# A change to a kernel

A Trainium2 kernel in raw Bass. Each change is traced through the code before it is run; then its result is given, and at the end why.

## The inputs

From the reference program:

~~~python
D_MODEL = 1024
BATCH = 1
SEQ = 256
DEPTH = 2
N_MIXERS = 2
N_HEADS = 16
HEAD_DIM = D_MODEL // N_HEADS
BLOCK_Q = 128
POOL_WINDOWS = (2, 4, 8, 16)
N_POOL_GROUPS = len(POOL_WINDOWS)
POOL_GROUP = D_MODEL // N_POOL_GROUPS
D_FF = 2816
PLE_DIM = 256
EPS = 1e-6
CHUNK = 64
Q_BLOCK = 128
ROPE_THETA = 10000.0
LN_EPS = 1e-5
RMS_EPS = 1e-6
DN_ALPHA = (2 * DEPTH) ** 0.25
DN_BETA = (8 * DEPTH) ** -0.25
N_MLA = (DEPTH + 1) // 2
N_DSA = DEPTH // 2
MLA_HEADS = 8
MLA_NOPE = 128
MLA_ROPE = 64
MLA_V = 128
MLA_Q_RANK = 384
MLA_KV_RANK = 256
MLA_IN = MLA_Q_RANK + MLA_KV_RANK + MLA_ROPE
DSA_HEADS = 8
DSA_HEAD_DIM = D_MODEL // DSA_HEADS
IDX_HEADS = 8
IDX_DIM = 64
DSA_TOPK_MAX = 256
DSA_HD = DSA_HEADS * DSA_HEAD_DIM
DSA_IN = 3 * DSA_HD + IDX_HEADS * IDX_DIM + IDX_DIM + IDX_HEADS
PEER_HEADS = 8
PEER_NKEYS = 128
PEER_EXPERTS = PEER_NKEYS * PEER_NKEYS
PEER_QDIM = 256
PEER_TOPK = 16
PEER_TOK_BLOCK = 128
_drawn_inputs = setup_inputs
def setup_inputs(seed=0):
    out = dict(first_inputs(seed))
    for name, value in second_inputs(seed + 1).items():
        if name != "x":
            out[name + "_2"] = value
    return out
def setup_inputs(seed=0):
    import zlib
    import numpy as np
    out = dict(_drawn_inputs(seed))
    spreads = {}
    factors = {'q_norm': 3.008,
     'k_norm': 3.19,
     'norm_ple': 3.528,
     'mla_q_norm_2': 8.0,
     'mla_kv_norm_2': 8.0}
    for name, (base, spread) in spreads.items():
        noise = np.random.default_rng([zlib.crc32(name.encode()), seed]).standard_normal(out[name].shape)
        drawn = base * np.exp(spread * noise) if base else spread * noise
        out[name] = __import__('jax').numpy.asarray(drawn.astype(out[name].dtype))
    for name, factor in factors.items():
        out[name] = (out[name] * factor).astype(out[name].dtype)
    return out
~~~

## The kernel

This version passes the check below. Parts that the changes do not touch are left out, as marked.

~~~python
import numpy as np
from contextlib import ExitStack, contextmanager
import concourse.bass as bass
from concourse import mybir
F32 = mybir.dt.float32
F32R = mybir.dt.float32r
U32 = mybir.dt.uint32
ALU = mybir.AluOpType
ACT = mybir.ActivationFunctionType
AX_X = mybir.AxisListType.X
P = 128
D = 1024
T = 256
TB = T // P
KD = D // P
DEPTH = 2
D_FF = 2816
FC = D_FF // P
HEADS, HD = 16, 64
WINDOWS = (2, 4, 8, 16)
EPS, LN_EPS = 1e-6, 1e-5
ALPHA = (2 * DEPTH) ** 0.25
Q_RANK, KV_RANK, ROPE = 384, 256, 64
H2 = 8
IDX = 64
KEEP = min(256, T // 4)
NK = 128
K16 = 16
UNIT = 1024
RAW, SPLIT = 6, 4
PAIR = 384
NEG = -1e30
TAKEN = -3e38
TURN = 12
RING = 6
HOT = 4
IDENT, IOTA, HALF, ONE, QG, KG, G_MLA = 0, 128, 256, 257, 258, 259, 260
G_NORM = 265
G_LN = G_NORM + 8 * KD
N_CONST = G_LN + 2 * DEPTH * 2 * KD
ARENA = NK * T
A_Q, A_K, A_V, A_QT, A_KT = 0, 2048, 4096, 6144, 8192
A_STAY, A_LOGW = 10240, 16384
A_LN, A_SOFT = 22528, 25600
A_STICKC = 27136
A_FFN = 24576
A_XN, A_SQ = 28672, 30720
A_POOLC, A_SCALE = 10240, 12288
M_C, M_QR, M_ROT, M_QRT, M_KRD, M_KRT, M_RA, M_RB, M_SM, M_PT, M_ROPE = (
    0, 2048, 3072, 10240, 11264, 11520, 12288, 13312, 16384, 19456, 27136)
S_I, S_IROT, S_IT, S_KID, S_KIT, S_RA, S_RB, S_SM, S_PT, S_QROT, S_KROT, S_IDX, S_ROPE, S_RELU, S_W, S_SEL = (
    12288, 13568, 10240, 11264, 11520, 14592, 16640, 18688, 21760, 24832, 18688, 26880, 27648, 30720,
    31488, 32256)
E_Q, E_SK, E_S = 0, 4096, 28672
X_P0, X_P1, X_CA, X_CB, X_I1, X_I2, X_G = 0, 256, 512, 768, 1024, 1280, 1536
STICK_COLS, ROPE_COLS = PAIR + 2 * P, 768
def unit_plan():
    ffn = 3 * FC
    plan = []
    for i in range(DEPTH):
        plan += [("ffn", ffn)]
        plan += [("qkv", 3 * KD), ("wo", KD)] if i == 0 else [("pool", KD), ("grp", 2)]
        plan += [("ffn", ffn), ("gate", KD), ("ple", 3)]
    plan += [("mla_in", KD), ("mla_qr", 2), ("mla_qn", 3), ("mla_kn", 2), ("mla_v", 2), ("mla_o", KD)]
    plan += [("peer_q", 16), ("down", NK), ("up", NK)]
    plan += [("dsa_in", 4 * KD), ("dsa_o", KD)]
    plan += [("peer_q", 16), ("down", NK), ("up", NK)]
    return plan
SPREAD = 8
PAIRS = 3
POOL_HOT, ACT_HOT = 2, 2
TOPK_STEPS = 14
KEPT_MLA = 3 + 1 + DEPTH + 1
N_UNITS = sum(n for _, n in unit_plan()) + SPLIT
N_UNITS += N_UNITS % RAW
class Tally:
    def __init__(self, eng, start=()):
        self.eng, self.at, self.step, self.i = eng, dict(start), {}, None
    def value(self, sem):
        v = self.at.get(sem.name, 0)
        return v if self.i is None else v + self.step.get(sem.name, 0) * self.i
    def after(self, sem, n=1):
        self.at[sem.name] = self.at.get(sem.name, 0) + n
        return self.value(sem)
    skip = after
    @contextmanager
    def loop(self, turns, steps):
        base = dict(self.at)
        self.step = {s.name: n for s, n in steps}
        with self.eng.Fori(0, turns) as i:
            self.i = i
            yield i
        for name in set(self.at) | set(self.step):
            grew = self.at.get(name, 0) - base.get(name, 0)
            assert grew == self.step.get(name, 0), (name, grew, self.step.get(name, 0))
            self.at[name] = base.get(name, 0) + grew * turns
        self.i, self.step = None, {}
def program(nc, stream, x_in_dram, consts, stickc, poolc, scalec, ropec, lnc, subkeys, out):
    with ExitStack() as ctx:
# ... lines 100 to 102 left out
        arena = ctx.enter_context(nc.sbuf_tensor("arena", [P, ARENA], F32))
        first_hot = ctx.enter_context(nc.sbuf_tensor("first_hot", [P, HOT, 4, NK], F32))
        second_hot = ctx.enter_context(nc.sbuf_tensor("second_hot", [P, HOT, 4, NK], F32))
        raw = ctx.enter_context(nc.sbuf_tensor("raw", [P, RAW, UNIT], F32))
        def in_place(name, shape, offset):
            return nc.alloc_sbuf_tensor_at(name, shape, F32R, offset=offset)
# ... lines 109 to 113 left out
        def sb(name, shape, dt=F32):
            return ctx.enter_context(nc.sbuf_tensor(name, shape, dt))
        def sem(name):
            return ctx.enter_context(nc.semaphore(name))
# ... lines 118 to 120 left out
        zero = sb("zero", [1, P], F32R)
        small = sb("small", [P, 96])
        stats = sb("stats", [P, 48])
        pad = sb("pad", [P, 2048])
        hot = sb("hot", [P, 4, T])
        rank = sb("rank", [P, 112])
        rank_u = sb("rank_u", [P, 80], U32)
        ps = ctx.enter_context(nc.psum_tensor("ps", [P, 8, 512], F32))
# ... lines 129 to 135 left out
        dve_step = sem("dve_step")
        pool_step = sem("pool_step")
        pool_past = sem("pool_past")
        x_ready = sem("x_ready")
        stat_ready = sem("stat_ready")
# ... lines 141 to 180 left out
        hot_ready = sem("hot_ready")
        hot1_done = sem("hot1_done")
        hot2_done = sem("hot2_done")
        hot3_done = sem("hot3_done")
        gates_done = sem("gates_done")
        gates_used = sem("gates_used")
        eh_hi = sem("eh_hi")
        eh_ready = sem("eh_ready")
        out_done = sem("out_done")
        ident = cst[:, IDENT:IDENT + P]
        iota = cst[:, IOTA:IOTA + P]
        def area(at, n):
            return arena[:, at:at + n]
        def tok(at, n):
            return area(at, TB * n).rearrange("p (b n) -> p b n", b=TB)
        def blk(at, n, w=T):
            return area(at, n * w).rearrange("p (k t) -> p k t", k=n)
        def acc(s, n=D):
            return ps[:, 4 * s:4 * s + 4, :].rearrange("p (b h) c -> p b (h c)", b=TB)[:, :, 0:n]
        diag, sq = tok(A_XN, P), tok(A_SQ, D)
        xT = blk(A_XN, KD)
        q_tok, k_tok, v_tok = tok(A_Q, D), tok(A_K, D), tok(A_V, D)
        qT, kT = blk(A_QT, KD), blk(A_KT, KD)
        silu, prod = blk(A_FFN, 2), blk(A_FFN + 2 * T, 2)
        keep = arena[:, :].rearrange("p (c t) -> p c t", t=T)
        stay, logw = blk(A_STAY, HEADS, PAIR), blk(A_LOGW, HEADS, PAIR)
        sigma = tok(A_Q, D)
        ln_g, ln_b = pad[:, 0:D], pad[:, D:2 * D]
        N_PAIRS = HEADS // 2
        near = pad[:, 0:HOT * ACT_HOT * NK].rearrange("p (s n) -> p s n", n=NK)
        block = ctx.enter_context(nc.Block())
        @block.sync
        def _(sp):
            sp.dma_start(x[:, :, :], x_in_dram.rearrange("(b p) d -> p b d", b=TB)).then_inc(x_in, 16)
            for u in range(RAW):
                sp.dma_start(raw[:, u, :], stream[u]).then_inc(landed[u], 16)
            with sp.Fori(1, N_UNITS // RAW) as i:
                for s in range(RAW):
                    sp.wait_ge(unit_used, i * RAW + (s - RAW + 1))
                    sp.dma_start(raw[:, s, :], stream[i * RAW + s]).then_inc(landed[s], 16)
            sp.wait_ge(x_ready, TB * (4 * DEPTH + 2 * DEPTH))
            sp.dma_start(out.rearrange("(b p) d -> p b d", b=TB), x[:, :, :]).then_inc(out_done, 16)
            sp.wait_ge(out_done, 16)
        @block.gpsimd
        def _(pool):
            t = Tally(pool)
            pool.dma_start(cst[:, :], consts).then_inc(consts_in, 16)
            pool.wait_ge(consts_in, 16)
            def power(src, dst, n):
                pool.wait_ge(var_ready, t.after(var_ready))
                pool.tensor_tensor(small[:, dst:dst + n], small[:, src:src + n],
                                   cst[:, HALF:HALF + 1].broadcast_to([P, n]), ALU.pow).then_inc(rstd_ready, 1)
            def norm():
                for b in range(TB):
                    power(b, 16 + b, 1)
            def x_changed():
                pool.wait_ge(x_ready, t.after(x_ready, TB))
            def stick_breaking():
                m = area(A_STICKC, PAIR).unsqueeze(1).broadcast_to([P, 2, PAIR])
                soft = blk(A_SOFT, 4, PAIR)
                for p in range(N_PAIRS):
                    pool.wait_ge(soft_done, t.after(soft_done))
                    pool.tensor_tensor(stay[:, 2 * p:2 * p + 2, :], soft[:, 2 * (p % 2):2 * (p % 2) + 2, :], m,
                                       ALU.mult).then_inc(stay_ready, 1)
                for p in range(N_PAIRS):
                    pool.wait_ge(w_exp, t.after(w_exp))
                    w = logw[:, 2 * p:2 * p + 2, :]
                    pool.tensor_tensor(w, w, m, ALU.mult).then_inc(w_ready, 1)
# ... lines 249 to 256 left out
                    pool.dma_start(area(A_SCALE, D), scalec).then_inc(pool_in, 16)
                if i == 0:
                    power(32, 64, 32)
                    power(32, 64, 32)
                    pool.wait_ge(stick_in, t.after(stick_in, 16))
                    stick_breaking()
                x_changed()
                norm()
                x_changed()
                norm()
                x_changed()
            for i in range(DEPTH):
                at = M_ROPE if i == 0 else S_ROPE
                pool.dma_start(area(at, ROPE_COLS), ropec).then_inc(rope_in, 16)
                pool.dma_start(pad[:, :], lnc[2 * i]).then_inc(ln_in, 16)
                if i == 0:
                    power(0, 16, 4)
                norm()
                x_changed()
                pool.dma_start(area(E_SK, 2048), subkeys[i]).then_inc(subkeys_in, 16)
                pool.wait_ge(hot_ready, t.after(hot_ready, 3))
                def one_hots(q, s):
                    first = small[:, 80 + 4 * s:80 + 4 * s + POOL_HOT]
                    pool.tensor_copy(first, hot[:, 0, bass.ds(q * 4, POOL_HOT)]).then_inc(pool_step, 1)
                    pool.wait_ge(pool_step, t.after(pool_step))
                    pool.sem_inc(pool_past, 1)
                    for j in range(POOL_HOT):
                        ins = pool.tensor_scalar(first_hot[:, s, j, :], iota, first[:, j:j + 1], None, ALU.is_equal)
                    ins.then_inc(hot1_done, 1)
                for s in range(HOT):
                    one_hots(s, s)
                with t.loop(T // (4 * HOT) - 1, [(gates_done, HOT), (pool_step, HOT)]) as n:
                    for s in range(HOT):
                        pool.wait_ge(gates_done, t.after(gates_done))
                        one_hots(n * HOT + (HOT + s), s)
                t.skip(gates_done, HOT)
                pool.wait_ge(gates_used, t.after(gates_used, T // 4))
                pool.dma_start(pad[:, :], lnc[2 * i + 1]).then_inc(ln_in, 16)
                norm()
                x_changed()
        @block.scalar
        def _(act):
            t = Tally(act, {unit_used.name: -SPLIT})
            units = [0]
            def step(ins):
                ins.then_inc(act_step, 1)
                act.wait_ge(act_step, t.after(act_step))
            def split(n=1):
                for _ in range(n):
                    u = units[0]
                    units[0] += 1
                    act.wait_ge(landed[u % RAW], t.after(landed[u % RAW], 16))
                    free = t.after(unit_used)
                    if u >= SPLIT:
                        act.wait_ge(unit_used, free)
                    act.activation(w_hi[:, u % SPLIT, :], raw[:, u % RAW, :], ACT.Copy).then_inc(hi_done, 1)
            def unit_steps(n):
                return [(landed[s], 16 * n // RAW) for s in range(RAW)] + [(unit_used, n)]
            def looped_split(turns, n):
                with t.loop(turns, unit_steps(n)):
                    split(n)
            def squares(pending=0, first=False):
                for b in range(TB):
                    if first:
                        act.wait_ge(x_in, 16)
                    else:
                        act.wait_ge(x_ready, t.after(x_ready))
                    act.activation(sq[:, b, :], x[:, b, :], ACT.Square,
                                   accum_out=small[:, 8 + b:9 + b]).then_inc(stat_ready, 1)
                    if b < pending:
                        split()
            def turned_high(gain=None, banks=4):
                for b in range(banks):
                    act.wait_ge(turned, t.after(turned))
                    if gain is None:
                        ins = act.activation(act_hi[:, 2 * b:2 * b + 2, :], ps[:, 4 + b, :], ACT.Copy)
                    else:
                        for k in (2 * b, 2 * b + 1):
                            ins = act.activation(act_hi[:, k, :], ps[:, 4 + b, (k % 2) * T:(k % 2) * T + T],
                                                 ACT.Copy, scale=cst[:, gain + k:gain + k + 1])
                    ins.then_inc(turned_hi, 1)
            def turned_ln(n):
                for b in range(4):
                    act.wait_ge(turned, t.after(turned))
                    for k in (2 * b, 2 * b + 1):
                        g = G_LN + 2 * KD * n + k
                        ins = act.activation(xT[:, k, :], ps[:, 4 + b, (k % 2) * T:(k % 2) * T + T], ACT.Identity,
                                             scale=cst[:, g:g + 1], bias=cst[:, g + KD:g + KD + 1])
                    step(ins)
                    act.activation(act_hi[:, 2 * b:2 * b + 2, :], xT[:, 2 * b:2 * b + 2, :],
                                   ACT.Copy).then_inc(turned_hi, 1)
            def keep_turned(dst, banks, gain=1.0):
                for n, b in enumerate(banks):
                    act.wait_ge(turned, t.after(turned))
                    act.activation(dst[:, 512 * n:512 * n + 512], ps[:, b, :], ACT.Copy,
                                   scale=gain).then_inc(turned_kept, 1)
            def product_done():
                act.wait_ge(unit_used, t.value(unit_used))
            def keep_acc(dst, s, n=D, func=ACT.Copy):
                product_done()
                for b in range(TB):
                    ins = act.activation(dst[:, b, :], acc(s, n)[:, b, :], func)
                ins.then_inc(acc_kept, 1)
            def norm(g, pending=0, first=False):
                squares(pending, first)
                turned_high(G_NORM + KD * g)
            def ffn():
                def chunk(s, units_after=1):
                    act.wait_ge(unit_used, t.value(unit_used) + units_after)
                    act.activation(silu[:, s, :], ps[:, 4 + s, 0:T], ACT.Silu).then_inc(silu_done, 1)
                    split()
                    act.wait_ge(h_ready, t.after(h_ready))
                    act.activation(h_hi[:, s, :], prod[:, s, :], ACT.Copy).then_inc(h_hi_ready, 1)
                    split(2)
# ... lines 371 to 375 left out
            def stick_breaking():
                ln = blk(A_LN, 8, PAIR)
                for g in range(0, N_PAIRS, 4):
# ... lines 379 to 384 left out
                    for p in range(g, g + 4):
                        m = ln[:, 2 * (p % 4):2 * (p % 4) + 2, :]
                        act.activation(m, m, ACT.Ln, bias=cst[:, ONE:ONE + 1]).then_inc(ln_done, 1)
                for p in range(N_PAIRS + 1):
                    if p < N_PAIRS:
# ... lines 390 to 394 left out
            def heads_high(k, bank):
                act.wait_ge(o_done, t.after(o_done))
                act.activation(act_hi[:, k, :], ps[:, bank, 0:T], ACT.Copy).then_inc(o_hi, 1)
# ... lines 398 to 412 left out
            def layer_norm():
                for b in range(TB):
                    act.wait_ge(mean_ready, t.after(mean_ready))
                    act.activation(sq[:, b, :], x[:, b, :], ACT.Square,
                                   bias=small[:, 12 + b:13 + b],
                                   accum_out=small[:, 10 + b:11 + b]).then_inc(stat_ready, 1)
            for i in range(DEPTH):
                if i == 0:
# ... lines 421 to 451 left out
            for i in range(DEPTH):
# ... lines 453 to 496 left out
                else:
# ... lines 498 to 511 left out
                    for h in range(H2):
                        act.wait_ge(i_done, t.after(i_done))
                        if h >= 2:
                            act.wait_ge(relu_used, t.after(relu_used))
                        act.activation(relu[:, h % 2, :], ps[:, 4 + h % 4, 0:PAIR], ACT.Relu).then_inc(relu_done, 1)
                    t.skip(relu_used, 2)
                    attention(S_SM, S_PT)
                split(KD)
# ... lines 520 to 528 left out
                def activate(c, j):
                    act.wait_ge(unit_used, t.value(unit_used) + 1)
                    act.activation(keep[:, bass.ds(c, 1), :].rearrange("p a t -> p (a t)"),
                                   ps[:, 4 + j % 4, 0:T], ACT.Gelu).then_inc(work_kept, 1)
                    split()
                turn = PAIRS * SPREAD
                with t.loop(NK // turn, [(scores_taken, PAIRS)] + unit_steps(turn)) as n:
                    for j in range(turn):
                        if j == turn - 1:
                            act.wait_ge(scores_taken, t.after(scores_taken, PAIRS))
                        activate(n * turn + j, j)
                act.wait_ge(scores_taken, t.after(scores_taken))
                for j in range(SPREAD):
                    activate(NK - SPREAD + j, j)
                    if j == SPREAD - 3:
                        act.wait_ge(best_ready, t.after(best_ready))
                        act.activation(pad[:, X_G:X_G + T], pad[:, X_G:X_G + T], ACT.Exp).then_inc(gates_exp, 1)
                act.wait_ge(turned, t.after(turned))
                act.activation(hot[:, 0:2, :].rearrange("p a t -> p (a t)"), ps[:, 4, :], ACT.Copy).then_inc(hot_ready, 1)
                act.wait_ge(turned, t.after(turned))
                act.activation(hot[:, 2, :], ps[:, 5, 0:T], ACT.Copy).then_inc(hot_ready, 1)
                act.activation(hot[:, 3, :], ps[:, 5, 0:T], ACT.Copy, scale=-1.0).then_inc(hot_ready, 1)
                act.wait_ge(hot_ready, t.after(hot_ready, 3))
                def one_hots(q, s):
                    for j in range(ACT_HOT):
                        d = near[:, ACT_HOT * s + j, :]
                        ins = act.activation(d, iota, ACT.Abs, bias=hot[:, 1, bass.ds(q * 4 + (4 - ACT_HOT + j), 1)],
                                             scale=-1.0)
                    step(ins)
                    for j in range(ACT_HOT):
                        at = q * 4 + (4 - ACT_HOT + j)
                        ins = act.activation(second_hot[:, s, 4 - ACT_HOT + j, :], near[:, ACT_HOT * s + j, :], ACT.Relu,
                                             bias=hot[:, 2, bass.ds(at, 1)], scale=hot[:, 3, bass.ds(at, 1)])
                    ins.then_inc(hot3_done, 1)
                for s in range(HOT):
                    one_hots(s, s)
                with t.loop(T // (4 * HOT) - 1, [(gates_done, HOT), (act_step, HOT)]) as n:
                    for s in range(HOT):
                        act.wait_ge(gates_done, t.after(gates_done))
                        one_hots(n * HOT + (HOT + s), s)
                t.skip(gates_done, HOT)
                act.wait_ge(gates_used, t.after(gates_used, T // 4))
                def chunk_high(c, j):
                    act.activation(act_hi[:, j, :], keep[:, bass.ds(c, 1), :].rearrange("p a t -> p (a t)"),
                                   ACT.Copy).then_inc(eh_hi, 1)
                for j in range(RING):
                    chunk_high(j, j)
                with t.loop(NK // TURN, unit_steps(TURN)) as n:
                    for j in range(TURN):
                        split()
                        chunk_high(n * TURN + (RING + j), j % RING)
                for j in range(NK % TURN - RING):
                    split()
                    chunk_high(NK - NK % TURN + RING + j, j % RING)
# ... lines 583 to 585 left out
        def _(dve):
            t = Tally(dve)
            units = [0]
            def step(ins):
                ins.then_inc(dve_step, 1)
                dve.wait_ge(dve_step, t.after(dve_step))
            def split(n=1):
                for _ in range(n):
                    u = units[0]
                    units[0] += 1
                    dve.wait_ge(hi_done, t.after(hi_done))
                    dve.tensor_tensor(w_lo[:, u % RAW, :], raw[:, u % RAW, :],
                                      w_hi[:, u % SPLIT, :].bitcast(F32), ALU.subtract).then_inc(lo_done, 1)
            def product_done(pending=0):
                dve.wait_ge(unit_used, t.at[hi_done.name] + pending - SPLIT)
            def variance(b, at, eps):
                dve.wait_ge(stat_ready, t.after(stat_ready))
                dve.tensor_scalar(small[:, b:b + 1], small[:, at + b:at + b + 1], 1.0 / D, eps, ALU.mult,
                                  ALU.add).then_inc(var_ready, 1)
            def turned_low(gain=None):
                for b in range(4):
                    dve.wait_ge(turned_hi, t.after(turned_hi))
                    if gain is None:
                        ins = dve.tensor_tensor(act_lo[:, 2 * b:2 * b + 2, :].rearrange("p k t -> p (k t)"),
                                                ps[:, 4 + b, :],
                                                act_hi[:, 2 * b:2 * b + 2, :].rearrange("p k t -> p (k t)").bitcast(F32),
                                                ALU.subtract)
                    else:
                        for k in (2 * b, 2 * b + 1):
                            ins = low_with_gain(k, ps[:, 4 + b, (k % 2) * T:(k % 2) * T + T], gain)
                    ins.then_inc(act_ready, 1)
            def low_with_gain(k, src, gain):
                return dve.scalar_tensor_tensor(act_lo[:, k, :], src, cst[:, gain + k:gain + k + 1],
                                                act_hi[:, k, :].bitcast(F32), ALU.mult, ALU.subtract)
            def turned_ln():
                for b in range(4):
                    dve.wait_ge(turned_hi, t.after(turned_hi))
                    dve.tensor_tensor(act_lo[:, 2 * b:2 * b + 2, :], xT[:, 2 * b:2 * b + 2, :],
                                      act_hi[:, 2 * b:2 * b + 2, :].bitcast(F32), ALU.subtract).then_inc(act_ready, 1)
            def norm(g, pending=0, late=0):
                for b in range(TB):
                    variance(b, 8, EPS)
                    if b == 0 and pending == 1:
                        split()
                    dve.wait_ge(rstd_ready, t.after(rstd_ready))
                    dve.tensor_scalar(diag[:, b, :], ident, small[:, 16 + b:17 + b], None,
                                      ALU.mult).then_inc(rows_ready, 1)
                    if b < pending and pending > 1:
                        split()
                split(max(0, pending - TB) + late)
                turned_low(G_NORM + KD * g)
            def ffn():
                def chunk(s, units_after=2):
                    dve.wait_ge(silu_done, t.after(silu_done))
                    dve.tensor_tensor(prod[:, s, :], silu[:, s, :], ps[:, 4 + s, T:2 * T],
                                      ALU.mult).then_inc(h_ready, 1)
                    split()
                    dve.wait_ge(h_hi_ready, t.after(h_hi_ready))
                    dve.tensor_tensor(h_lo[:, s, :], prod[:, s, :], h_hi[:, s, :].bitcast(F32),
                                      ALU.subtract).then_inc(h_lo_ready, 1)
                    split(units_after)
# ... lines 647 to 652 left out
                for b in range(TB):
                    dve.scalar_tensor_tensor(x[:, b, :], acc(0)[:, b, :], 0.5, x[:, b, :], ALU.mult,
                                             ALU.add).then_inc(x_ready, 1)
            def head_norm(rows, scale, eps):
                dve.wait_ge(acc_kept, t.after(acc_kept))
                flat = rows.rearrange("p b n -> p (b n)")
# ... lines 659 to 670 left out
            def heads_low(k, bank):
                dve.wait_ge(o_hi, t.after(o_hi))
                dve.tensor_tensor(act_lo[:, k, :], ps[:, bank, 0:T], act_hi[:, k, :].bitcast(F32),
                                  ALU.subtract).then_inc(act_ready, 1)
# ... lines 675 to 696 left out
            def rope(dst, src, ra, rb, at, half):
# ... lines 698 to 708 left out
                return dve.tensor_tensor(dst[:, :, :, half:2 * half], a2, b2, ALU.add)
            def heads_of(at, h, d, row=None, off=0):
                row = row or h * d
                return tok(at, row)[:, :, off:off + h * d].rearrange("p b (h d) -> p b h d", h=h)
            def attention(sm_at, mask, scale):
                sm = blk(sm_at, H2, PAIR)
                parts = ((0, P), (P, PAIR))
# ... lines 716 to 751 left out
            def finish_x():
                dve.wait_ge(ln_in, t.after(ln_in, 16))
                for b in range(TB):
                    xb = x[:, b, :]
                    step(dve.tensor_tensor(xb, xb, ln_g, ALU.mult))
                    dve.tensor_tensor(xb, xb, ln_b, ALU.add).then_inc(x_ready, 1)
# ... lines 758 to 792 left out
            for i in range(DEPTH):
# ... lines 794 to 893 left out
                def take(n):
                    dve.tensor_copy(p0, arena[:, bass.ds(n * T + E_S, T)]).then_inc(scores_taken, 1)
                    dve.wait_ge(scores_taken, t.after(scores_taken))
                def first8(n):
                    for f in range(2):
                        ins = dve.max(val[:, 16 * f:16 * f + 8], p0[:, NK * f:NK * f + NK])
                    step(ins)
                def first8_at(n):
                    for f in range(2):
                        v, row = val[:, 16 * f:16 * f + 8], slice(NK * f, NK * f + NK)
                        dve.max_index(idx_u[:, 16 * f:16 * f + 8], v, p0[:, row])
                        ins = dve.match_replace(p1[:, row], v, p0[:, row], TAKEN)
                    step(ins)
                def second8(n):
                    for f in range(2):
                        ins = dve.max(val[:, 16 * f + 8:16 * f + 16], p1[:, NK * f:NK * f + NK])
                    step(ins)
                def second8_at(n):
                    for f in range(2):
                        v, row = val[:, 16 * f + 8:16 * f + 16], slice(NK * f, NK * f + NK)
                        ins = dve.max_index(idx_u[:, 16 * f + 8:16 * f + 16], v, p1[:, row])
                    step(ins)
                    step(dve.tensor_tensor(grid(ca), col16(val[:, 0:16]), row16(val[:, 16:32]), ALU.add))
                def best8(n):
                    step(dve.max(best[:, 0:8], ca))
                    dve.tensor_copy(idx_f, idx_u)
                    dve.max_index(pos[:, 0:8], best[:, 0:8], ca)
                    step(dve.match_replace(cb, best[:, 0:8], ca, TAKEN))
                def best16(n):
                    step(dve.max(best[:, 8:16], cb))
                    dve.tensor_copy(pad[:, bass.ds(n * K16 + X_G, K16)], best)
                    step(dve.max_index(pos[:, 8:16], best[:, 8:16], cb))
                    dve.tensor_scalar(ab_u[:, 0:16], pos, 4, None, ALU.logical_shift_right)
                    step(dve.tensor_scalar(ab_u[:, 16:32], pos, 15, None, ALU.bitwise_and))
                    step(dve.tensor_copy(ab_f, ab_u))
                def decode(n):
                    step(dve.tensor_tensor(eq, i16.unsqueeze(1).broadcast_to([P, 2 * K16, K16]),
                                           ab_f.unsqueeze(2).broadcast_to([P, 2 * K16, K16]), ALU.is_equal))
                    for f in range(2):
                        half = eq[:, K16 * f:K16 * f + K16, :]
                        ins = dve.tensor_tensor(half, half, row16(idx_f[:, K16 * f:K16 * f + K16]), ALU.mult)
                    step(ins)
                    step(dve.tensor_reduce(pad[:, X_I1:X_I1 + 2 * T].rearrange("p (f t) -> p f t", f=2)
                                           [:, :, bass.ds(n * K16, K16)],
                                           eq.rearrange("p (f k) a -> p f k a", f=2), AX_X, ALU.add))
                dve.wait_ge(work_kept, t.after(work_kept, 2 * H2 + 8))
                t.skip(work_kept, NK)
                pieces = [first8, first8_at, second8, second8_at, best8, best16, decode]
                def pair(n):
                    take(n)
                    for j in range(SPREAD):
                        split()
                        if j < len(pieces):
                            pieces[j](n)
                with t.loop(NK // (PAIRS * SPREAD), [(hi_done, PAIRS * SPREAD), (scores_taken, PAIRS),
                                                     (dve_step, PAIRS * TOPK_STEPS)]) as n:
                    for p in range(PAIRS):
                        pair(n * PAIRS + p)
                take(TB * H2 - 1)
                for j in range(SPREAD // 2):
                    split()
                    for piece in pieces[2 * j:2 * j + 2]:
                        piece(TB * H2 - 1)
                g3 = pad[:, X_G:X_G + T].rearrange("p (n k) -> p n k", k=K16)
                step(dve.tensor_copy(small[:, 32:48], g3[:, :, 0]))
                dve.tensor_tensor(g3, g3, small[:, 32:48].unsqueeze(2).broadcast_to([P, K16, K16]),
                                  ALU.subtract).then_inc(best_ready, 1)
                split(2)
                dve.wait_ge(gates_exp, t.after(gates_exp))
                step(dve.tensor_reduce(small[:, 48:64], g3, AX_X, ALU.add))
                step(dve.reciprocal(small[:, 64:80], small[:, 48:64]))
                dve.tensor_tensor(g3, g3, small[:, 64:80].unsqueeze(2).broadcast_to([P, K16, K16]),
                                  ALU.mult).then_inc(ranks_ready, 1)
                split(SPREAD // 2 - 2)
                dve.wait_ge(hot_ready, t.after(hot_ready, 3))
                def one_hots(q, s):
                    for j in range(POOL_HOT, 4):
                        dve.tensor_scalar(first_hot[:, s, j, :], iota, hot[:, 0, bass.ds(q * 4 + j, 1)], None,
                                          ALU.is_equal)
                    for j in range(4 - ACT_HOT):
                        ins = dve.tensor_scalar(second_hot[:, s, j, :], iota,
                                                hot[:, 1, bass.ds(q * 4 + j, 1)], hot[:, 2, bass.ds(q * 4 + j, 1)],
                                                ALU.is_equal, ALU.mult)
                    ins.then_inc(hot2_done, 1)
                def use_gates(q, s):
                    dve.wait_ge(gates_done, t.after(gates_done))
                    cols = keep[:, :, bass.ds(q * 4, 4)].rearrange("p c t -> p t c")
                    dve.tensor_tensor(cols, ps[:, 4 + s, :].rearrange("p (t c) -> p t c", t=4), cols,
                                      ALU.mult).then_inc(gates_used, 1)
                for s in range(HOT):
                    one_hots(s, s)
                with t.loop(T // (4 * HOT) - 1, [(gates_done, HOT)]) as n:
                    for s in range(HOT):
                        use_gates(n * HOT + s, s)
                        one_hots(n * HOT + (HOT + s), s)
                for s in range(HOT):
                    use_gates(T // 4 - HOT + s, s)
                dve.wait_ge(gates_used, t.after(gates_used, T // 4))
                def chunk_low(c, j):
                    dve.wait_ge(eh_hi, t.after(eh_hi))
                    dve.tensor_tensor(act_lo[:, j, :], keep[:, bass.ds(c, 1), :].rearrange("p a t -> p (a t)"),
                                      act_hi[:, j, :].bitcast(F32), ALU.subtract).then_inc(eh_ready, 1)
                for j in range(RING):
                    chunk_low(j, j)
                with t.loop(NK // TURN, [(hi_done, TURN), (eh_hi, TURN)]) as n:
                    for j in range(TURN):
                        split()
# ... lines 1001 to 1008 left out
        def _(pe):
            t = Tally(pe)
            units = [0]
            def unit():
                pe.wait_ge(lo_done, t.after(lo_done))
                units[0] += 1
                return units[0] - 1
            def mm3(dst, lhs, rhs, first, last, **kw):
                pe.matmul(dst, lhs[0], rhs[0], start=first, stop=False, **kw)
                pe.matmul(dst, lhs[0], rhs[1], start=False, stop=False, **kw)
                return pe.matmul(dst, lhs[1], rhs[0], start=False, stop=last, **kw)
            def w(s, lo, n):
                return w_hi[:, s % SPLIT, lo:lo + n], w_lo[:, s % RAW, lo:lo + n]
            def a(k, lo=0, n=T):
                return act_hi[:, k, lo:lo + n], act_lo[:, k, lo:lo + n]
            def rows(set_, n_units, n=D, fresh=True, at=0):
                for k in range(n_units):
                    if fresh and k % 2 == 0:
                        pe.wait_ge(act_ready, t.after(act_ready))
                    s = unit()
                    for b in range(TB):
                        lhs = a(at + k, P * b, P)
                        for lo in range(0, n, 512):
                            m = min(512, n - lo)
                            ins = mm3(ps[:, 4 * set_ + 2 * b + lo // 512, 0:m], lhs, w(s, lo, m), k == 0,
                                      k == n_units - 1)
                    ins.then_inc(unit_used, 1)
            def turn(blocks, bank):
                for n, src in enumerate(blocks):
                    for b in range(TB):
                        ins = pe.transpose(ps[:, bank, T * n + P * b:T * n + P * b + P], src[:, b, :], ident)
                ins.then_inc(turned, 1)
            def turn_rows(src, banks):
                for n, bank in enumerate(banks):
                    turn([src[:, :, P * k:P * k + P] for k in (2 * n, 2 * n + 1)], bank)
            def turn_x(product=False):
                for b in range(TB):
                    pe.wait_ge(rows_ready, t.after(rows_ready))
                    for k in range(KD):
                        dst = ps[:, 4 + k // 2, T * (k % 2) + P * b:T * (k % 2) + P * b + P]
                        src = x[:, b, P * k:P * k + P]
                        if product:
                            ins = pe.matmul(dst, src, diag[:, b, :], start=True, stop=True)
                        else:
                            ins = pe.transpose(dst, src, ident)
                        if b == TB - 1 and k % 2:
                            ins.then_inc(turned, 1)
            def norm():
                turn_x(True)
            def open_acc():
                for b in range(4):
                    pe.matmul(ps[:, b, :], zero[0:1, :], zero[0:1, :].unsqueeze(1).broadcast_to([1, 4, P]),
                              start=True, stop=False, skip_group_check=True)
            def ffn():
                def features(dst, fresh=False):
                    s = unit()
                    for k in range(KD):
                        if fresh and k % 2 == 0:
                            pe.wait_ge(act_ready, t.after(act_ready))
                        ins = mm3(dst, w(s, P * k, P), a(k), k == 0, k == KD - 1)
                    return ins
                def gate_up(s, fresh=False):
                    features(ps[:, 4 + s, 0:T], fresh).then_inc(unit_used, 1)
                    features(ps[:, 4 + s, T:2 * T]).then_inc(unit_used, 1)
                def down(s, last=False):
                    pe.wait_ge(h_lo_ready, t.after(h_lo_ready))
                    slot = unit()
                    for b in range(TB):
                        lhs = h_hi[:, s, P * b:P * b + P], h_lo[:, s, P * b:P * b + P]
                        for half in range(2):
                            ins = mm3(ps[:, 2 * b + half, :], lhs, w(slot, 512 * half, 512), False, last,
                                      skip_group_check=True)
                    ins.then_inc(unit_used, 1)
# ... lines 1082 to 1129 left out
                def scores(h):
                    if h >= 4:
                        pe.wait_ge(s_used, t.after(s_used))
                    s, both = ps[:, h % 4, :], terms(h)
                    for lo, q0, keys in ((0, 0, P), (P, P, T)):
                        for n, (k, q) in enumerate(both):
                            ins = pe.matmul(s[:, lo:lo + keys], q[:, q0:q0 + P], k[:, 0:keys], start=n == 0,
                                            stop=n == len(both) - 1)
                    ins.then_inc(s_done, 1)
# ... lines 1139 to 1216 left out
            for i in range(DEPTH):
# ... lines 1218 to 1239 left out
                    def head_features(first_bank, depth, at):
                        for n in range(H2 * depth):
                            if n % 8 == 0:
                                if n:
                                    ins.then_inc(unit_used, 1)
                                s = unit()
                            h, r = divmod(n, depth)
                            ins = mm3(ps[:, first_bank + h // 2, T * (h % 2):T * (h % 2) + T],
                                      w(s, P * (n % 8), P), a(at + r), r == 0, r == depth - 1)
                        ins.then_inc(unit_used, 1)
# ... lines 1250 to 1260 left out
                    def terms(h):
                        r = slice(64 * (h % 2), 64 * (h % 2) + 64)
                        return (kT[:, h, :], qT[:, h, :]), (krT[r, :], qrT[r, h // 2, :])
# ... lines 1264 to 1295 left out
                def expert_features(bank, fresh=False):
                    s = unit()
                    for k in range(KD):
                        if fresh and k % 2 == 0:
                            pe.wait_ge(act_ready, t.after(act_ready))
                        ins = mm3(ps[:, 4 + bank, 0:T], w(s, P * k, P), a(k), k == 0, k == KD - 1)
                    ins.then_inc(unit_used, 1)
# ... lines 1303 to 1329 left out
                def gate_matrices(s):
                    pe.wait_ge(hot1_done, t.after(hot1_done))
                    pe.wait_ge(hot2_done, t.after(hot2_done))
                    pe.wait_ge(hot3_done, t.after(hot3_done))
                    for j in range(4):
                        ins = pe.matmul(ps[:, 4 + s, NK * j:NK * j + NK], first_hot[:, s, j, :],
                                        second_hot[:, s, j, :], start=True, stop=True)
                    ins.then_inc(gates_done, 1)
                for s in range(HOT):
                    gate_matrices(s)
                with t.loop(T // (4 * HOT) - 1, [(hot1_done, HOT), (hot2_done, HOT), (hot3_done, HOT),
                                                 (gates_used, HOT)]):
                    for s in range(HOT):
                        pe.wait_ge(gates_used, t.after(gates_used))
                        gate_matrices(s)
                pe.wait_ge(gates_used, t.after(gates_used, HOT))
                open_acc()
                def expert_down(j, last=False):
                    pe.wait_ge(eh_ready, t.after(eh_ready))
                    s = unit()
                    for b in range(TB):
                        for half in range(2):
                            ins = mm3(ps[:, 2 * b + half, :], a(j, P * b, P), w(s, 512 * half, 512), False, last,
                                      skip_group_check=True)
                    ins.then_inc(unit_used, 1)
# ... lines 1355 to 1359 left out
def _columns(w, chunk=P):
    k, n = w.shape
    return w.reshape(k // P, P, n // chunk, chunk).transpose(2, 1, 0, 3).reshape(n // chunk, P, -1)
def _blocks(w):
    return w.reshape(-1, P, w.shape[1])
def _padded(units):
    out = np.zeros(units.shape[:2] + (UNIT,), np.float32)
    out[:, :, :units.shape[2]] = units
    return out
def _heads(w, depth):
    a = w.reshape(depth, P, H2, P).transpose(1, 2, 0, 3).reshape(P, -1)
    return a.reshape(P, -1, UNIT).transpose(1, 0, 2)
def _stream(v):
    parts = []
    def ffn(gu, down):
        g, d = _columns(gu), _blocks(down)
        out = np.empty((3 * FC, P, UNIT), np.float32)
        order = [("g", 0), ("u", 0)]
        for c in range(1, FC):
            order += [("g", c), ("u", c), ("d", c - 1)]
        order += [("d", FC - 1)]
        for n, (kind, c) in enumerate(order):
            out[n] = g[c] if kind == "g" else g[FC + c] if kind == "u" else d[c]
        parts.append(out)
# ... lines 1384 to 1397 left out
    def peer(i):
        parts.append(_columns(v["peer_w_q_2"][i]))
        down = v["peer_w_down_2"][i].reshape(NK, NK, KD, P)
        parts.append(down.transpose(1, 3, 2, 0).reshape(NK, P, UNIT))
        parts.append(v["peer_w_up_2"][i].reshape(NK, NK, D).transpose(1, 0, 2))
# ... lines 1403 to 1419 left out
def _consts(v):
# ... lines 1421 to 1425 left out
    c[:, QG] = np.tile(v["q_norm"][0], 2)
    c[:, KG] = np.tile(v["k_norm"][0], 2)
# ... lines 1428 to 1453 left out
    for at, dim in ((0, ROPE), (512, P)):
# ... lines 1455 to 1465 left out
def kernel(**inputs):
# ... lines 1467 to 1484 left out
    args = [nc.dram_tensor(f"in_{name}", a.shape, mybir.dt.from_np(a.dtype), kind="ExternalInput").ap()
            for name, a in arrays.items()]
    out = nc.dram_tensor("out", (T, D), F32, kind="ExternalOutput").ap()
# ... lines 1488 to 1491 left out
~~~

## The check

Each version is built for the chip and then run in the instruction-level simulator with its race detector on. The run must end, and the outputs must be finite and agree with the reference within bounds. A version can fail by a data race, a semaphore race, a deadlock, NaN or inf, wrong values, a read of memory that it has not written, or a refusal by the build. The simulator fills memory that was never written with NaN and refuses most reads of bytes that still belong to an earlier tile.

## Change 1, to the kernel above

~~~diff
--- before.py
+++ after.py
@@ -68,7 +68,8 @@
     return plan
 SPREAD = 8
 PAIRS = 3
-POOL_HOT, ACT_HOT = 2, 2
+POOL_HOT, ACT_HOT = (3, 2, 3, 2), (2, 2, 3, 2)
+assert len(POOL_HOT) == len(ACT_HOT) == HOT
 TOPK_STEPS = 14
 KEPT_MLA = 3 + 1 + DEPTH + 1
 N_UNITS = sum(n for _, n in unit_plan()) + SPLIT
@@ -207,7 +208,7 @@
         sigma = tok(A_Q, D)
         ln_g, ln_b = pad[:, 0:D], pad[:, D:2 * D]
         N_PAIRS = HEADS // 2
-        near = pad[:, 0:HOT * ACT_HOT * NK].rearrange("p (s n) -> p s n", n=NK)
+        near = pad[:, 0:HOT * 4 * NK].rearrange("p (s n) -> p s n", n=NK)
         block = ctx.enter_context(nc.Block())
         @block.sync
         def _(sp):
@@ -275,20 +276,25 @@
                 x_changed()
                 pool.dma_start(area(E_SK, 2048), subkeys[i]).then_inc(subkeys_in, 16)
                 pool.wait_ge(hot_ready, t.after(hot_ready, 3))
-                def one_hots(q, s):
-                    first = small[:, 80 + 4 * s:80 + 4 * s + POOL_HOT]
-                    pool.tensor_copy(first, hot[:, 0, bass.ds(q * 4, POOL_HOT)]).then_inc(pool_step, 1)
+                first = small[:, 80:80 + 4 * HOT]
+                def indices(n):
+                    pool.tensor_copy(first, hot[:, 0, bass.ds(n * 4 * HOT, 4 * HOT)]).then_inc(pool_step, 1)
                     pool.wait_ge(pool_step, t.after(pool_step))
                     pool.sem_inc(pool_past, 1)
-                    for j in range(POOL_HOT):
-                        ins = pool.tensor_scalar(first_hot[:, s, j, :], iota, first[:, j:j + 1], None, ALU.is_equal)
+                def one_hots(s):
+                    for j in range(POOL_HOT[s]):
+                        ins = pool.tensor_scalar(first_hot[:, s, j, :], iota, first[:, 4 * s + j:4 * s + j + 1],
+                                                 None, ALU.is_equal)
                     ins.then_inc(hot1_done, 1)
+                indices(0)
                 for s in range(HOT):
-                    one_hots(s, s)
-                with t.loop(T // (4 * HOT) - 1, [(gates_done, HOT), (pool_step, HOT)]) as n:
+                    one_hots(s)
+                with t.loop(T // (4 * HOT) - 1, [(gates_done, HOT), (pool_step, 1)]) as n:
+                    indices(n + 1)
                     for s in range(HOT):
                         pool.wait_ge(gates_done, t.after(gates_done))
-                        one_hots(n * HOT + (HOT + s), s)
+                        pool.sem_inc(pool_past, 1)
+                        one_hots(s)
                 t.skip(gates_done, HOT)
                 pool.wait_ge(gates_used, t.after(gates_used, T // 4))
                 pool.dma_start(pad[:, :], lnc[2 * i + 1]).then_inc(ln_in, 16)
@@ -550,15 +556,14 @@
                 act.activation(hot[:, 3, :], ps[:, 5, 0:T], ACT.Copy, scale=-1.0).then_inc(hot_ready, 1)
                 act.wait_ge(hot_ready, t.after(hot_ready, 3))
                 def one_hots(q, s):
-                    for j in range(ACT_HOT):
-                        d = near[:, ACT_HOT * s + j, :]
-                        ins = act.activation(d, iota, ACT.Abs, bias=hot[:, 1, bass.ds(q * 4 + (4 - ACT_HOT + j), 1)],
-                                             scale=-1.0)
+                    for j in range(4 - ACT_HOT[s], 4):
+                        ins = act.activation(near[:, 4 * s + j, :], iota, ACT.Abs,
+                                             bias=hot[:, 1, bass.ds(q * 4 + j, 1)], scale=-1.0)
                     step(ins)
-                    for j in range(ACT_HOT):
-                        at = q * 4 + (4 - ACT_HOT + j)
-                        ins = act.activation(second_hot[:, s, 4 - ACT_HOT + j, :], near[:, ACT_HOT * s + j, :], ACT.Relu,
-                                             bias=hot[:, 2, bass.ds(at, 1)], scale=hot[:, 3, bass.ds(at, 1)])
+                    for j in range(4 - ACT_HOT[s], 4):
+                        ins = act.activation(second_hot[:, s, j, :], near[:, 4 * s + j, :], ACT.Relu,
+                                             bias=hot[:, 2, bass.ds(q * 4 + j, 1)],
+                                             scale=hot[:, 3, bass.ds(q * 4 + j, 1)])
                     ins.then_inc(hot3_done, 1)
                 for s in range(HOT):
                     one_hots(s, s)
@@ -967,10 +972,10 @@
                 split(SPREAD // 2 - 2)
                 dve.wait_ge(hot_ready, t.after(hot_ready, 3))
                 def one_hots(q, s):
-                    for j in range(POOL_HOT, 4):
+                    for j in range(POOL_HOT[s], 4):
                         dve.tensor_scalar(first_hot[:, s, j, :], iota, hot[:, 0, bass.ds(q * 4 + j, 1)], None,
                                           ALU.is_equal)
-                    for j in range(4 - ACT_HOT):
+                    for j in range(4 - ACT_HOT[s]):
                         ins = dve.tensor_scalar(second_hot[:, s, j, :], iota,
                                                 hot[:, 1, bass.ds(q * 4 + j, 1)], hot[:, 2, bass.ds(q * 4 + j, 1)],
                                                 ALU.is_equal, ALU.mult)
~~~

### Trace

1. The hunks.
- Constants: `POOL_HOT` and `ACT_HOT` become tuples per slot s, (3,2,3,2) and (2,2,3,2).
- `near` grows from 1024 to 2048 columns of `pad`.
- Pool: `first` becomes `small[:, 80:96]`, one copy per trip in `indices(n)`. `pool_step` steps 1 per trip. A `sem_inc(pool_past, 1)` follows each `gates_done` wait.
- Act: `one_hots` uses rows `near[:, 4*s+j]` for j in `4-ACT_HOT[s]..3`.
- DVE: the j ranges follow the tuples.

2. Coverage. Is each `first_hot[:, s, j]` and `second_hot[:, s, j]` written by exactly one engine?
- `first_hot`: Pool writes j < `POOL_HOT[s]`, DVE the rest. For s=0,2 that is Pool 0..2 and DVE 3. For s=1,3 it is Pool 0..1 and DVE 2..3.
- `second_hot`: DVE writes `range(4-ACT_HOT[s])`, Act the rest. For s=2 that is DVE 0 and Act 1..3. Otherwise DVE 0..1 and Act 2..3.
No range is empty, so `ins` is bound everywhere. Each `hotN_done` still gets one increment per slot, matching `gate_matrices`.

3. Indices. T // (4·HOT) − 1 = 15 trips. `indices(0)` copies `hot[:,0,0:16]`. Trip n copies from (n+1)·16, so trip 0 takes 16:32, trip 7 takes 128:144 and trip 14 takes 240:256, inside T = 256. Column 4s+j of `first` holds token (n+1)·16+4s+j. DVE uses q = 4n+4+s, token 4q+j = 16n+16+4s+j. These agree. `small` is [P, 96], so 80:96 ends exactly at its edge, and it lies in SBUF, which GpSimd may reach. `hot[:,0,:]` is written by the first Act copy, and Pool reads it after `wait_ge(hot_ready, +3)`.

4. Counts. Each trip calls `t.after(pool_step)` once and `t.after(gates_done)` four times, which equals the declared steps (1, HOT), so the `Tally.loop` assert holds. With a base B before the layer, the waits are B+1 in the prologue, B+2 in trip 0 and B+16 in trip 14. Only the copy increments `pool_step`, and each is waited for before the next. The `gates_done` waits of a trip run 4n+1..4n+4 as before. No wait was added, and the `pool_step` wait moved to the head of the trip needs only Pool's own copy just before it, so no new cycle exists. `pool_past` totals (1 + 15·5)·2 = 152 against 128 before. No printed line waits on it.

5. `near`. Act writes rows 2,3 | 6,7 | 9,10,11 | 14,15, up to column 2048, the width of `pad`. Rows 9..11 are columns 1152:1536, which overlap X_I1 (1024:1280) and X_I2 (1280:1536). Rows 14,15 are 1792:2048, just past X_G (1536:1792). Is the overlap with the index arrays ordered? `decode` writes them on DVE, each write with a `step`, ahead of the `ranks_ready` increment. Act's `one_hots` comes after two `wait_ge(turned)` and the copies of banks 4 and 5 into `hot`. The PE lines that read X_I1, X_I2 and X_G are left out (1303 to 1329). Act's waits on `turned` precede both copies, and `turn` puts that increment on its last transpose. The Trainium skill, "TensorE: Matmul & The Clock Gate", states that matmuls complete in program order. On the printed lines the overlap is closed.

6. `near` afterwards. Rows of different slots are disjoint. A row is rewritten one trip later behind `wait_ge(gates_done)`, whose matmuls waited on `hot3_done`, carried by the last Relu of that slot. The DMA of `lnc[2*i+1]` into `pad` follows `wait_ge(gates_used, +64)`, which comes after every gate matrix and so after every `hot3_done`.

7. Reads of `first` after the copy. `wait_ge(pool_step)` stands between the copy and all `tensor_scalar` reads of that trip, which closes the read-after-write.

8. The copy against the previous trip's reads. In the old code the copy into slot s stood behind `wait_ge(gates_done)` for that slot. PE raised that count only after `hot1_done`, which the last reader of those columns incremented on completion. The change moves the copy to the head of the trip, in front of those waits. Trip 0 runs:
- prologue: ten `tensor_scalar` instructions read `first` as a pointer scalar, the last two at columns 12 and 13, with `hot1_done` on four of them;
- then directly `tensor_copy(first, hot[:,0,16:32])`, writing columns 0..15.
Pool has waited on nothing since `pool_step` B+1, which precedes those ten reads. Pool never waits on `hot1_done`, and its first `gates_done` wait comes after the copy. In trip 1 Pool has seen `gates_done` 4 above its base, which covers only the prologue's readers, not trip 0's. The same holds up to trip 14. No semaphore orders this write after those reads.

9. Does the queue itself order it? The Trainium skill, "GPSIMD Engine Reference", says each core serves its own 16 partitions and starts instruction N+1 once it finishes its share of N. Its warning concerns reading what a different core wrote. Here reader and writer cover the same 128 partitions at the same positions, so each partition's read and later write fall to one core. The page gives each Q7 core a strict per-core sequence, and the reader's scalar is consumed while that core runs its share. On those terms the write follows the read in every partition. The printed code holds no comparable Pool case: successive `power(32, 64, 32)` calls have waits on `var_ready` between them. How the race detector treats a same-engine write after a read without a semaphore, the Trainium skill does not say. The pair is ordered by the cores' sequence and by no semaphore.

10. Neighbours of the new `sem_inc`. It sits between `wait_ge(gates_done)` and the first `tensor_scalar` into `first_hot[:, s, 0]`, the position where the old code had the copy, its wait and a `sem_inc`. It is a sequencer instruction issued after the wait has passed, so the writes to `first_hot[:, s]` remain behind the matmuls that read that slot. Several unwaited increments of `pool_past` cannot confuse a wait that no printed line contains.

11. Weighing. Coverage, indices, counts and bounds close, and no deadlock, refusal or unwritten read shows. The riskiest new access is the copy into `small[:, 80:96]` at the head of each trip, which lost the `gates_done` wait that covered the earlier readers. What closes it is the per-core order of step 9: a write after a read, on one engine, over identical partitions, while the read-after-write direction keeps `wait_ge(pool_step)`. The values come out right under that order. If the detector demands a semaphore for this pair, it reports a data race in trip 0 of the first layer. The forecast is a pass, with that race as the one substantial alternative.

Verdict before the run: it passes the check (chance of passing: 57 in 100).

### Result

The version failed with a data race.

~~~text
RaceCondition: Single-core race (core 0)
WRITE(small) without proper synchronization with prior op READ(small) which is Pool instruction #51, but this WRITE is only synchronized with Pool instructions through #50.
Prior Instruction I-230 :  PL TensorScalarPtr out=[dt.float32@first_hot_set:[[2048, 128], [1, 128]]] in=[dt.float32@cst_set+128:[[393, 128], [1, 128]], dt.float32@small_set+80:[[96, 128], [1, 1]]] op0=AluOpType.is_equal reverse0=False op1=AluOpType.bypass reverse1=False apply_transpose=False is_tensor_scalar_addr=False is_scalar_tensor_tensor=False is_tensor_tensor_scan=False negate_second_output=False 
Current Instruction I-245 :  PL TensorCopy out=[dt.float32@small_set+80:[[96, 128], [1, 16]]] in=[dt.float32@hot_set:R[Pool_tmp_254][[1024, 128], [1, 16]]]  update:S[pool_step]++1
~~~

## Trying a fix

Step 8 found it: I-245 is the loop's `tensor_copy` into `small` at 80, I-230 (Pool #51) the prologue's slot 0 reader; `pool_step` covers only #50. Waiting there for `hot1_done`, HOT per trip, covers every reader and keeps one copy per trip and the per-slot `gates_done` waits.

~~~diff
--- before.py
+++ after.py
@@ -290,5 +290,7 @@
                 for s in range(HOT):
                     one_hots(s)
-                with t.loop(T // (4 * HOT) - 1, [(gates_done, HOT), (pool_step, 1)]) as n:
+                with t.loop(T // (4 * HOT) - 1, [(gates_done, HOT), (pool_step, 1), (hot1_done, HOT)]) as n:
+                    pool.wait_ge(hot1_done, t.after(hot1_done, HOT))
+                    pool.sem_inc(pool_past, 1)
                     indices(n + 1)
                     for s in range(HOT):
@@ -297,4 +299,5 @@
                         one_hots(s)
                 t.skip(gates_done, HOT)
+                t.skip(hot1_done, HOT)
                 pool.wait_ge(gates_used, t.after(gates_used, T // 4))
                 pool.dma_start(pad[:, :], lnc[2 * i + 1]).then_inc(ln_in, 16)
~~~

Trip n waits for B + 4(n + 1) on `hot1_done`, all issued earlier by Pool itself, so the wait must end and every reader of `first` has completed. The declared step is 4, and the skip brings the tally to B + 64 for the second layer. Later increments follow the wait in Pool's own order. The remaining risk is a fault hidden behind this one, most likely in the enlarged `near` or around `pool_past`. Chance of passing: 85 in 100.

The patched version passed the check.

The run confirms that waiting for all four slots' `hot1_done` clears the reported pair and that the larger `near` passes; the patched version was not run on a chip. The patch cures the fault and keeps one copy per trip, and that copy now starts only after the preceding comparisons on Pool have completed. No printed line waits on `pool_past`, which the patch raises once more per trip.

## Why change 1 failed

The rule comes from the message: a Pool write must be synchronized with an earlier Pool read of the same bytes, and queue order does not count. Before the change, PE's `gates_done` carried the readers' completion to each slot's copy in the loop.

The Trainium skill, "GPSIMD Engine Reference", warns of reading partitions that another core wrote. This is a write after a read on the same partitions, so harm on a chip is unclear (not run).

The trace in hindsight. Step 8 found the exact pair: "No semaphore orders this write after those reads." Its counts hold. Step 9 then argued from the cores' own sequence: "On those terms the write follows the read in every partition." The GPSIMD page has a core finish its share of one instruction before it starts the next, which supports that order within one core. It is still no semaphore, and step 9 left the detector's view open. The false step is step 11: it took this order as what closes the access, and so forecast a pass.

Step 9 also noted that no comparable unguarded Pool case was printed. That was a reason for doubt. Step 11 ranked an order it could not confirm above a gap present in every trip.

Step 5 raised the `near` overlap with X_I1 and X_I2. The patched version keeps it and passes, which supports its closure in the simulator only. The run of the patched version showed no second fault.

To carry over. When a GpSimd write into a reused scratch buffer is hoisted above the wait that used to precede it, list the previous trip's readers, and for the first trip the prologue's, and find a semaphore wait or an explicit drain that covers their completion. With neither, forecast a data race even though reader and writer share the Pool queue.
